# A change to a kernel

A Trainium2 kernel in raw Bass. Each change is traced through the code before it is run; then its result is given, and at the end why.

## The inputs

From the reference program:

~~~python
D_MODEL = 1024
BATCH = 1
SEQ = 1024
DEPTH = 2
DEC_BATCH = 8
DEC_SEQ = 1
PAST_LEN = 2048
PAGE_SIZE = 128
N_A = DEPTH // 2
N_B = DEPTH - N_A
GLA_HEADS = 4
GLA_DK = D_MODEL // 2 // GLA_HEADS
GLA_DV = (3 * D_MODEL // 4) // GLA_HEADS
GLA_QK = GLA_HEADS * GLA_DK
GLA_V = GLA_HEADS * GLA_DV
GLA_RANK = 16
GLA_TAU = 16.0
GLA_CHUNK = 64
HEAD_DIM = 64
DIL_KV_HEADS = 4
DIL_PAIRS = ((128, 1), (512, 4), (2048, 16))
N_GROUPS = len(DIL_PAIRS)
WIN_MAX = max(w for w, _ in DIL_PAIRS)
B_Q = N_GROUPS * DIL_KV_HEADS * HEAD_DIM
B_KV = DIL_KV_HEADS * HEAD_DIM
MEM_TOKENS = 256
MEM_HEADS = 4
MEM_Q = MEM_HEADS * HEAD_DIM
A_SPLITS = [GLA_QK, 2 * GLA_QK, 2 * GLA_QK + GLA_V, 2 * GLA_QK + 2 * GLA_V,
            2 * GLA_QK + 2 * GLA_V + GLA_RANK]
A_IN = 2 * GLA_QK + 2 * GLA_V + GLA_RANK + MEM_Q
A_OUT = GLA_V + MEM_Q
B_IN = B_Q + MEM_Q
B_OUT = B_KV + MEM_Q
D_FF = -(-8 * D_MODEL // (3 * 256)) * 256
ROPE_THETA = 10000.0
EPS = 1e-6
def setup_inputs(seed: int = 0) -> dict:
    key = jax.random.key(seed)
    ks = iter(jax.random.split(key, 32))
    def nrm(shape, scale):
        return jax.random.normal(next(ks), shape, jnp.float32) * scale
    def gain(shape):
        return 1.0 + nrm(shape, 0.05)
    win_rows = min(WIN_MAX, PAST_LEN)
    return {
        "x_prompt": nrm((BATCH, SEQ, D_MODEL), 1.0),
        "x_sample": nrm((DEC_BATCH, DEC_SEQ, D_MODEL), 1.0),
        "state_gla": nrm((N_A, DEC_BATCH, GLA_HEADS, GLA_DK, GLA_DV), 0.5),
        "cache_win_k": nrm((DEC_BATCH, win_rows, DIL_KV_HEADS, HEAD_DIM), 1.0),
        "cache_win_v": nrm((DEC_BATCH, win_rows, DIL_KV_HEADS, HEAD_DIM), 1.0),
        "cache_mem_k": nrm((DEPTH, DEC_BATCH, MEM_TOKENS, MEM_HEADS, HEAD_DIM), 1.0),
        "cache_mem_v": nrm((DEPTH, DEC_BATCH, MEM_TOKENS, MEM_HEADS, HEAD_DIM), 1.0),
        "mem_prompt": nrm((BATCH, MEM_TOKENS, D_MODEL), 1.0),
        "norm1": gain((DEPTH, D_MODEL)),
        "norm2": gain((DEPTH, D_MODEL)),
        "a_w_in": nrm((N_A, D_MODEL, A_IN), D_MODEL ** -0.5),
        "a_w_gate2": nrm((N_A, GLA_RANK, GLA_QK), GLA_RANK ** -0.5),
        "a_b_gate": nrm((N_A, GLA_QK), 0.1),
        "a_g_onorm": gain((N_A, GLA_DV)),
        "a_w_out": nrm((N_A, A_OUT, D_MODEL), A_OUT ** -0.5),
        "kv_norm": gain((D_MODEL,)),
        "w_kv": nrm((D_MODEL, 2 * B_KV), D_MODEL ** -0.5),
        "g_k": gain((HEAD_DIM,)),
        "b_w_in": nrm((N_B, D_MODEL, B_IN), D_MODEL ** -0.5),
        "b_g_q": gain((N_B, HEAD_DIM)),
        "b_w_out": nrm((N_B, B_OUT, D_MODEL), B_OUT ** -0.5),
        "mem_norm": gain((DEPTH, D_MODEL)),
        "w_mem_kv": nrm((DEPTH, D_MODEL, 2 * MEM_Q), D_MODEL ** -0.5),
        "g_mem_q": gain((DEPTH, HEAD_DIM)),
        "g_mem_k": gain((DEPTH, HEAD_DIM)),
        "w_ffn_gu": nrm((DEPTH, D_MODEL, 2 * D_FF), D_MODEL ** -0.5),
        "w_ffn_down": nrm((DEPTH, D_FF, D_MODEL), D_FF ** -0.5),
    }
def setup_inputs(seed=0):
    import zlib
    import numpy as np
    out = dict(_drawn_inputs(seed))
    spreads = {}
    factors = {'b_g_q': 8.0, 'g_mem_q': 8.0}
    for name, (base, spread) in spreads.items():
        noise = np.random.default_rng([zlib.crc32(name.encode()), seed]).standard_normal(out[name].shape)
        drawn = base * np.exp(spread * noise) if base else spread * noise
        out[name] = __import__('jax').numpy.asarray(drawn.astype(out[name].dtype))
    for name, factor in factors.items():
        out[name] = (out[name] * factor).astype(out[name].dtype)
    return out
~~~

## The kernel

This version passes the check below. Parts that the changes do not touch are left out, as marked.

~~~python
from contextlib import ExitStack
import numpy as np
import concourse.bass as bass
from concourse import mybir
F32 = mybir.dt.float32
F32R = mybir.dt.float32r
BF16 = mybir.dt.bfloat16
U8 = mybir.dt.uint8
ACT = mybir.ActivationFunctionType
ALU = mybir.AluOpType
AX = mybir.AxisListType
P = 128
D = 1024
KT = D // P
SEQ, NB = 1024, 8
T = SEQ + NB
CH = T // 3
NCH = 3
MEM = 256
# ... lines 20 to 24 left out
JFF = FF // (2 * P)
EPS = 1e-6
WSLOT = 3
# ... lines 28 to 30 left out
A_M, A_R, A_Q, A_K, A_V, A_G = range(0, 2), (2,), range(3, 7), range(7, 11), range(11, 17), range(17, 23)
# ... lines 32 to 35 left out
U_MEM = 0
# ... lines 37 to 43 left out
G_N1, G_N2, G_KV, G_MN = 0, 16, 32, 40
G_MQ, G_MK, G_Q, G_K, G_ON, G_BIAS = 56, 58, 60, 61, 62, 64
NG = 68
# ... lines 47 to 86 left out
    before = {0: blk - 1 if blk >= 1 else None, 1: blk - 4 if blk >= 4 else None, 2: None}[g]
# ... lines 88 to 94 left out
def trunk_program(nc, x_d, mem_d, w_d, cst_d, lvl_d, tri_d, gain_d, gate2_d, rope_d, state_d,
# ... lines 96 to 98 left out
    with ctx:
        def at(name, shape, offset, dt=F32):
            return nc.alloc_sbuf_tensor_at(name, shape, dt, offset=offset)
        def bank(i):
            return ctx.enter_context(nc.psum_tensor(f"bank{i}", [P, 512], F32))
        def sem(name):
            return ctx.enter_context(nc.semaphore(name))
        ROW = T * 4
        O_W = 16512
        w_raw = at("w_raw", [P, WSLOT, 1024], O_W)
        w_hi = at("w_hi", [P, WSLOT, 1024], O_W + 12288, F32R)
        w_lo = at("w_lo", [P, WSLOT, 1024], O_W + 24576, F32R)
        O_X = O_W + 36864
        x_hi = at("x_hi", [P, KT, T], O_X, F32R)
        x_lo = at("x_lo", [P, KT, T], O_X + KT * ROW, F32R)
        O_H = O_X + 2 * KT * ROW
        h = at("h", [P, KT, T], O_H)
        O_C = O_H + KT * ROW
        cst = at("cst", [P, NCST], O_C)
        ident, ones, head_ones = cst[:, 0:128], cst[:, 128:256], cst[:, 256:384]
# ... lines 119 to 121 left out
        gain = at("gain", [P, NG], O_C + 4128)
        mk_t = at("mk_t", [P, 2, 2, MEM], O_C + 4416)
        mv_t = at("mv_t", [P, 2, 2, MEM], O_C + 8512)
        hsq = at("hsq", [P, 2, CH], O_C + 12608)
        turn_in = at("turn_in", [P, 2, CH], O_C + 15360)
        zero = at("zero", [P, 1], O_C + 18112)
        O_L = O_C + 18144
# ... lines 129 to 134 stand in the diff
        q_a = at("q_a", [P, H, T], O_L)
        k_a = at("k_a", [P, H, T], O_L + 4 * ROW)
        v_tok = at("v_tok", [P, NBLK, H * DV], O_L + 8 * ROW)
        o_a = at("o_a", [P, 6, T], O_L)
        O_V = O_L + 8 * ROW
        mq_a = at("mq_a", [P, 2, T], O_H)
# ... lines 141 to 209 left out
        gate_bufs = [(at("z_0", [P, T], O_H + 5 * ROW + 5120)[:], at("zt_0", [P, T], O_C + 12608)[:])] + [(z, zt[:]) for z in (ring[:, 0], ring[:, 1], at("z_3", [P, T], O_WS + 4096)[:])]
        cks = [at("ck_a", [P, 2, NB, MEM], O_X + 20480), at("ck_b", [P, 2, NB, MEM], O_H)]
        cvs = [[at("cv_a0", [P, NB, MEM], O_X + 49216), at("cv_a1", [P, NB, MEM], O_WS + 8192)],
               [at("cv_b0", [P, NB, MEM], O_H + 16384), at("cv_b1", [P, NB, MEM], O_H)]]
        q_blks = [at("q_blk_a", [P, 2, NB, 32], O_WS + 20480), at("q_blk_b", [P, 2, NB, 32], O_C + 4416)]
        p_blks = [at("p_blk_a", [P, 2, NB, 32], O_WS + 22528), at("p_blk_b", [P, 2, NB, 32], O_C + 8512)]
        dps = [at("dp_a", [P, MEM], O_X + 47168), at("dp_b", [P, MEM], O_C + 3104)]
        dst4s = [at("dst4_a", [P, 4], O_S + 1024), at("dst4_b", [P, 4], O_H + 32768)]
        banks = [bank(i) for i in range(8)]
        mem_bk = banks[7][:, 0:MEM]
        g_spill = nc.dram_tensor("g_spill", [P, 6, T], F32, kind="Internal").ap()
        h_spill = nc.dram_tensor("h_spill", [P, KT, T], F32, kind="Internal").ap()
        s_wg = sem("w_scaled")
        s_w = [sem(f"w_landed{i}") for i in range(WSLOT)]
        s_whi, s_wlo, s_wused = sem("w_hi_made"), sem("w_split"), sem("w_used")
        s_cst, s_gain, s_lvl = sem("constants_landed"), sem("gains_landed"), sem("level_masks_landed")
        s_mem = [sem("mem_landed0"), sem("mem_landed1")]
        s_x = [sem(f"x_landed{c}") for c in range(NCH)]
        s_zero = sem("zero_set")
        s_sq, s_f1, s_fold, s_sum, s_ln, s_rs = sem("squares"), sem("squares_halved"), sem("squares_folded"), sem("square_sums"), sem("logs"), sem("rstds")
        s_xt, s_hi, s_lo = sem("normed"), sem("hi_made"), sem("split")
# ... lines 231 to 237 stand in the diff
        s_spill = [sem("gate_spilled0"), sem("gate_spilled1")]
        s_res = sem("residual_added")
        s_tsq, s_tacc = sem("tile_squares"), sem("tile_squares_added")
        s_sil, s_hid, s_hhi, s_hlo, s_down = (sem(n) for n in ("silu", "hidden", "hidden_hi", "hidden_split", "down_added"))
        s_gate2 = sem("gate2_landed")
        s_z, s_zb, s_zt, s_la, s_bc, s_as, s_be = (sem("gla_" + n) for n in (
            "gates", "gates_kept", "gate_terms", "log_decays", "cumulated", "sample_decays", "block_decays"))
        s_df, s_ex, s_mu, s_ss, s_cp, s_sz, s_kt, s_kv, s_st, s_go, s_oe = (sem("gla_" + n) for n in (
            "exponents", "decays", "decayed", "level_scores", "scores_kept", "scores_cleared", "keys_kept", "updates", "states", "outs", "outs_kept"))
        s_gst, s_sin, s_sout = sem("gla_state_written"), sem("sample_states_landed"), sem("sample_states_written")
        s_prep, s_sx, s_sxk, s_su, s_sn, s_so, s_sst, s_sy = (sem("sample_" + n) for n in (
            "operands_made", "operands_turned", "operands_kept", "updates", "states", "outs", "outs_normed", "outs_gated"))
        s_bs = sem("gla_block_sums")
        s_gland, s_gsmp, s_orm, s_osc, s_otp, s_y, s_chi, s_clo = (sem(n) for n in (
            "gate_landed", "sample_gates_landed", "out_rstds", "out_normed", "outs_turned", "outs_gated", "mix_hi", "mix_split"))
        s_rope, s_rsw, s_rc, s_rs_ = (sem("rope_" + n) for n in ("landed", "swapped", "cos", "sin_and_sum"))
        s_tri_in, s_tri, s_sel, s_ones3, s_kp, s_hsp = (sem(n) for n in (
            "masks_landed", "masks_cast", "head_rows_made", "ones_set", "window_keys_turned", "residual_spilled"))
        s_v3t, s_v3 = sem("window_values_turned"), sem("window_values_kept")
        s_w1, s_m1, s_mt, s_mr, s_nm = (sem("window_" + n) for n in ("scores", "max", "max_turned", "max_rows", "max_negated"))
        s_w2, s_we, s_wo, s_woc, s_wl, s_wor, s_wod = (sem("window_" + n) for n in (
            "key_scores", "exps", "outs", "outs_copied", "sums_copied", "sums_inverted", "outs_scaled"))
        s_wc, s_wpz, s_wqb, s_wkn, s_d1, s_db, s_de, s_dr, s_dp, s_dpn_, s_dpt_, s_dptk_, s_dn, s_dnb_, s_dvn, s_do, s_dok = (
            sem("step_window_" + n) for n in ("cache_landed", "probs_cleared", "queries", "new_keys", "scores", "bias", "exps", "sums_inverted",
                                              "probs", "new_probs", "probs_turned", "probs_kept", "new_apart", "new_spread", "new_values", "outs", "outs_kept"))
        s_h = sem("residual_landed")
        s_cache = sem("cache_landed")
        s_sc, s_mx, s_nb, s_pe, s_ra, s_pn, s_pt, s_ptk, s_po, s_pok = (sem("mem_" + n) for n in (
            "scores", "max", "bias", "exps", "sums_inverted", "probs", "probs_turned", "probs_kept", "outs", "outs_kept"))
        s_qz, s_qb, s_dsc, s_dnb, s_dpe, s_dra, s_dpn, s_dpt, s_dptk, s_dpo, s_dpok = (sem("step_mem_" + n) for n in (
            "cleared", "queries", "scores", "bias", "exps", "sums_inverted", "probs", "probs_turned", "probs_kept", "outs", "outs_kept"))
        NORM_A1, NORM_A2, NORM_KV, NORM_B2 = (1 + 3 * i for i in range(4))
        SQ_A1, SQ_KV = 1, 4
# ... lines 271 to 273 left out
        def norm_bank(n, width):
            return banks[NORM_BANK[n]][:, 0:width]
# ... lines 276 to 335 left out
        HK = KT // 2
        halves_of = (slice(0, HD), slice(HD, P))
        def norm_half(n, half):
            return 2 * n + half
        def tile_ready(eng, mm0, u0, t, c):
            if c < NCH - 1:
                eng.wait_ge(s_mm, mm0 + (3 * c + t if t < 3 else 2 * t + c) + 1)
            else:
                eng.wait_ge(s_wused, u0 + t + 1)
        block = ctx.enter_context(nc.Block())
        @block.sync
        def _(sp):
            def x_in(c):
                sp.dma_start(h[:, :, chunk(c)], x_d[:, :, chunk(c)]).then_inc(s_x[c], 16)
# ... lines 350 to 357 stand in the diff
                        sp.wait_ge(s_wlo, WSLOT * g + (s + 1 - WSLOT))
                        sp.dma_start(w_raw[:, s], w_d[bass.ds(WSLOT * g + s, 1)].rearrange("a p n -> p (a n)")).then_inc(s_w[s], 16)
            def load_unit(u):
                sp.wait_ge(s_wlo, u + 1 - WSLOT)
                sp.dma_start(w_raw[:, u % WSLOT], w_d[u]).then_inc(s_w[u % WSLOT], 16)
            load_unit(3)
# ... lines 364 to 369 left out
            def gates_in(hh):
                half = slice(HD * (hh % 2), HD * (hh % 2) + HD)
# ... lines 372 to 374 left out
            sp.wait_ge(s_wused, U_AIN + NA_IN)
# ... lines 376 to 410 left out
            for u in range(NUNIT // WSLOT * WSLOT, NUNIT):
                sp.wait_ge(s_wlo, u + 1 - WSLOT)
                sp.dma_start(w_raw[:, u % WSLOT], w_d[u]).then_inc(s_w[u % WSLOT], 16)
        @block.gpsimd
        def _(pool):
            def split(s, landed, made, used):
                pool.wait_ge(s_w[s], landed)
                if used is not None:
                    pool.wait_ge(s_wused, used)
                nc.gpsimd.tensor_tensor(w_hi[:, s], w_raw[:, s], zero[:].broadcast_to([P, 1024]), ALU.add).then_inc(s_whi, 1)
                pool.wait_ge(s_whi, made)
                nc.gpsimd.tensor_tensor(w_lo[:, s], w_raw[:, s], w_hi[:, s].bitcast(F32), ALU.subtract).then_inc(s_wlo, 1)
            nc.gpsimd.memset(zero[:], 0.0).then_inc(s_zero, 1)
            pool.wait_ge(s_zero, 1)
            for u in range(W_BY_ACT):
                s = u % WSLOT
                pool.wait_ge(s_whi, u + 1)
                nc.gpsimd.tensor_tensor(w_lo[:, s], w_raw[:, s], w_hi[:, s].bitcast(F32), ALU.subtract).then_inc(s_wlo, 1)
# ... lines 429 to 448 left out
            pool.wait_ge(s_wused, U_AIN + NA_IN)
# ... lines 450 to 483 left out
            def scaled(t):
                u = U_KV + t
                g0 = G_KV if t in B_K or t in B_V else G_N1 + KT
                pool.wait_ge(s_w[u % WSLOT], 16 * (u // WSLOT + 1))
                rows = w_raw[:, u % WSLOT].rearrange("p (k m) -> p k m", k=KT)
                nc.gpsimd.tensor_tensor(rows, rows, gain[:, g0:g0 + KT].unsqueeze(2).broadcast_to([P, KT, P]), ALU.mult).then_inc(s_wg, 1)
            pool.wait_ge(s_gain, 16)
# ... lines 491 to 498 left out
            pool.wait_ge(s_wused, U_KV + NB_IN)
# ... lines 500 to 508 left out
            with pool.Fori((U_KV + NB_IN) // WSLOT, NUNIT // WSLOT) as g:
                for s in range(WSLOT):
                    split(s, 16 * g + 16, WSLOT * g + (s + 1), WSLOT * g + (s + 1 - WSLOT))
            for u in range(NUNIT // WSLOT * WSLOT, NUNIT):
                split(u % WSLOT, 16 * (u // WSLOT + 1), u + 1, u + 1 - WSLOT)
        @block.tensor
        def _(pe):
# ... lines 516 to 522 left out
                    pe.matmul(out, wh, xh, start=(i == 0), stop=False)
                    pe.matmul(out, wh, xl, start=False, stop=False)
                    mm = pe.matmul(out, wl, xh, start=False, stop=(i == n - 1))
                return mm
            def tile_parts(s, cols, nk=KT, base=0, row=0):
                def w(t, k):
# ... lines 529 to 535 stand in the diff
                    pe.wait_ge(s_tsq, 24 if n < NORM_B2 else 48)
                for k in range(nk):
                    src = sq[:, k, 0:width] if n < NORM_A2 or NORM_KV <= n < NORM_B2 else sq[:, ((n - 1) % NCH, SQ_LAST)[k], 0:width]
                    mm = pe.matmul(norm_bank(n, width), ones, src, start=(k == 0), stop=(k == nk - 1))
                mm.then_inc(s_sum, 1)
            def head_sum(i, width):
# ... lines 542 to 545 left out
            def mem_tile(t):
                pe.wait_ge(s_wlo, U_MEM + t + 1)
                middle = None
                if t == 0:
                    pe.wait_ge(s_ml0, 1)
                    middle = s_ml0, 2
                if t == 4:
                    pe.wait_ge(s_lo, 1)
                if t >= 6:
                    pe.wait_ge(s_ev, t - 5)
# ... lines 556 to 571 stand in the diff
                    a = NBLK * L + i
                    pe.wait_ge(s_hn, HN_B if L == 0 else HN_B + 3 * ((P * (i + 1) - 1) // CH) + 2)
                    if a >= 1:
                        pe.wait_ge(s_ptk, 2 * a)
                    if a == 0:
                        pe.wait_ge(s_mvt, 4)
                    for r in range(2):
                        for par in range(2):
                            mm = pe.matmul(banks[3 + par][:, r * MEM:(r + 1) * MEM], mq[halves_of[par], r, i * P:(i + 1) * P],
# ... lines 581 to 602 left out
            def step_product(u0, ev0, norm, n, t, c, between=None):
# ... lines 604 to 606 left out
                if n < 9:
                    pe.wait_ge(s_lo, norm_half(norm + c, 0))
                    middle = s_lo, norm_half(norm + c, 1)
                pe.wait_ge(s_ev, ev0 + max(n - 2, 0))
                mm = product(banks[n % 3][:, 0:CH], tile_parts((u0 + t) % WSLOT, chunk(c)), middle, between)
                mm.then_inc(s_mm if c < NCH - 1 else s_wused, 1)
# ... lines 613 to 624 left out
            for n, (t, c) in enumerate(STEPS_A):
# ... lines 626 to 637 left out
                if 0 <= i < 6:
                    pe.wait_ge(s_ev, 8 + 3 * (A_V[i] + 1))
# ... lines 640 to 683 left out
            def level_scores(hh, l):
# ... lines 685 to 689 left out
                if n == 1:
                    pe.wait_ge(s_ev, 8 + 3 * NA_IN)
# ... lines 692 to 770 left out
            pe.wait_ge(s_ev, 8 + 3 * NA_IN - 1)
# ... lines 772 to 804 left out
            for hh in range(H):
                half = slice(HD * (hh % 2), HD * (hh % 2) + HD)
                c0 = (hh // 2) * P
# ... lines 808 to 902 left out
            for n, (t, c) in enumerate(STEPS_B):
# ... lines 904 to 915 left out
                if n - 1 in ROPE_B:
                    i = ROPE_B.index(n - 1)
                    pe.wait_ge(s_ev, EV_KV + n)
# ... lines 919 to 925 left out
            pe.wait_ge(s_ev, EV_END)
# ... lines 927 to 996 left out
            def values_turned(i):
# ... lines 998 to 1000 left out
                for m in range(2):
                    for t in range(2):
                        c0 = (2 * m + t) * P
# ... lines 1004 to 1093 left out
                    pe.wait_ge(s_wl, 8)
                    pe.wait_ge(s_wod, 5)
                pe.wait_ge(s_clo, A_CLO + 2 * (c + 1))
            mix0 = [(mix_hi0[:, k] if k < 3 else mix_hi3[:, 0], mix_lo0[:, k]) for k in range(4)]
            tiles_product(STEPS_BO, U_BOUT, after_mix, s_res, 24, nk=4, per_unit=2,
                          between=sums_between({14: NORM_B2, 21: NORM_B2 + 1}), first_chunk=mix0)
# ... lines 1100 to 1108 stand in the diff
                act.wait_ge(log_sem, n + 1)
                nc.scalar.activation(out, out, ACT.Exp, scale=-0.5).then_inc(exp_sem, 1)
            def square_half(n, src, half, width):
                if n >= 1:
                    act.wait_ge(s_sum, n)
                k = slice(HK * half, HK * (half + 1))
                nc.scalar.activation(sq[:, k, 0:width], src[:, k], ACT.Square).then_inc(s_sq, 1)
            def chunk_square(c, half):
                act.wait_ge(s_x[c], 16)
                square_half(NORM_A1 + c, h[:, :, chunk(c)], half, CH)
            def unit_hi(u):
                act.wait_ge(s_w[u % WSLOT], 16 * (u // WSLOT + 1))
                if u >= WSLOT:
                    act.wait_ge(s_wused, u + 1 - WSLOT)
                nc.scalar.activation(w_hi[:, u % WSLOT], w_raw[:, u % WSLOT], ACT.Copy).then_inc(s_whi, 1)
            def norm_rstd(n, width):
                act.wait_ge(s_sum, n + 1)
                rstd_of(norm_bank(n, width), norm_bank(n, width), 1.0 / D, s_ln, s_rs, n)
            def norm_hi_half(n, dst, half):
                act.wait_ge(s_xt, norm_half(n, half))
                k = slice(HK * half, HK * (half + 1))
                nc.scalar.activation(dst[:, k], xt[:, k], ACT.Copy).then_inc(s_hi, 1)
            def norm_hi(n, dst):
                for half in range(2):
                    norm_hi_half(n, dst, half)
            def head_square(i, src):
                if i >= 2:
                    act.wait_ge(s_hsum, i - 1)
                nc.scalar.activation(hsq[:, i % 2, 0:src.shape[1]], src, ACT.Square).then_inc(s_hsq, 1)
# ... lines 1138 to 1160 stand in the diff
                    act.wait_ge(s_xt, 1)
                    nc.scalar.activation(x_hi[:, :, T - MEM:T], mem_xt[:, 1], ACT.Copy).then_inc(s_hi, 1)
                if t == 4:
                    norm_rstd(NORM_A1, CH)
                if t == 5:
                    norm_hi_half(NORM_A1, x_hi[:, :, chunk(0)], 0)
                    chunk_square(1, 0)
                    norm_hi_half(NORM_A1, x_hi[:, :, chunk(0)], 1)
                if t == 6:
                    chunk_square(1, 1)
            act.wait_ge(s_ev, 8)
            act.dma_start(mv_d, mv_raw[:]).then_inc(s_out, 16)
            def mem_attention(L, n):
                if n in MEM_AT[L]:
                    a = NBLK * L + MEM_AT[L].index(n)
                    act.wait_ge(s_nb, a + 1)
                    for par in range(2):
                        for r in range(2):
                            j = 2 * par + r
                            head = banks[3 + par][:, r * MEM:(r + 1) * MEM]
# ... lines 1181 to 1191 left out
            def mem_samples(L, part):
# ... lines 1193 to 1196 left out
                if part == 1:
                    act.wait_ge(s_dpt, L + 1)
                    for kt in range(2):
                        nc.scalar.activation(own_blocks(p_blk[:, kt], 2 * NB * 32), own_columns(bk[:, kt * P:(kt + 1) * P]), ACT.Copy).then_inc(s_dptk, 1)
            def gates(hh, part):
                z, temp = gate_bufs[hh]
                for c in range(NCH if part == 0 else 0):
# ... lines 1204 to 1211 left out
                    nc.scalar.activation(z[:, chunk(c)], banks[(3 if hh == 0 else 4) + c][:, 0:CH], ACT.Identity,
                                         bias=gain[:, G_BIAS + hh:G_BIAS + hh + 1]).then_inc(s_zb, 1)
# ... lines 1214 to 1226 left out
            for n, (t, c) in enumerate(STEPS_A):
                rows, scale = P, 1.0
                if t in A_Q:
                    dst, scale = q_a[:, t - A_Q[0], chunk(c)], float(P) ** -0.5
                elif t in A_K:
                    dst = k_a[:, t - A_K[0], chunk(c)]
                elif t in A_V or t in A_G:
                    i = t - A_V[0]
                    dst = ring[:, i % 2, chunk(c)]
# ... lines 1236 to 1239 left out
                elif t in A_R:
                    dst, rows = glr[:, chunk(c)], 16
                else:
                    dst = mq_a[:, t - A_M[0], chunk(c)]
# ... lines 1244 to 1248 left out
                nc.scalar.activation(dst, banks[n % 3][0:rows, 0:CH], ACT.Silu if t in A_G else ACT.Copy, scale=scale).then_inc(s_ev, 1)
                if n < len(HEAD_A):
                    if HN_MK + n >= 4:
                        act.wait_ge(s_ev, 8 + n + 1)
# ... lines 1253 to 1276 left out
                if t in A_G and c == NCH - 1:
                    act.wait_ge(s_ev, 8 + 3 * (t + 1))
                    i = t - A_V[0]
                    act.dma_start(g_spill[:, t - A_G[0]], ring[:, i % 2]).then_inc(s_spill[i % 2], 16)
            act.wait_ge(s_wused, U_AIN + NA_IN)
            act.wait_ge(s_ev, 8 + 3 * NA_IN)
            nc.scalar.preload_act_table_set("natural_log_exp_and_others")
            def keys_kept(hh):
# ... lines 1285 to 1288 left out
                for b in range(2):
                    nc.scalar.activation(k_tok[:, 4 * b:4 * b + 4], banks[2 * (n % 2) + b][:].rearrange("p (j m) -> p j m", j=4), ACT.Copy).then_inc(s_kt, 1)
# ... lines 1291 to 1309 left out
            def sample_kept(r):
# ... lines 1311 to 1318 left out
                nc.scalar.activation(v_one[:, r * DV:(r + 1) * DV], out, ACT.Copy, scale=o_st[:, 1, r:r + 1]).then_inc(s_sst, 1)
            def decays(hh, l):
# ... lines 1321 to 1328 left out
                if l == NLEV:
# ... lines 1330 to 1332 left out
                    nc.scalar.activation(b_sum[:], b_cum[:, P - 1::P], ACT.Copy, scale=1.0 / TAU).then_inc(s_bs, 1)
# ... lines 1334 to 1339 left out
            def between_decays(hh, l):
                if hh == 0:
# ... lines 1342 to 1347 left out
                    if l == 1:
                        act.wait_ge(s_sx, SX_VALUES)
                        nc.scalar.activation(v_one[:, 0:512], banks[4][:], ACT.Copy).then_inc(s_sxk, 1)
                        nc.scalar.activation(v_one[:, 512:768], banks[5][:, 0:256], ACT.Copy).then_inc(s_sxk, 1)
                    if l in (3, 4):
                        mem_samples(0, l - 3)
                    if l == 5:
                        act.wait_ge(s_sx, SX_KEYS)
                        for i in range(2):
                            nc.scalar.activation(k_one[:, 2 * i:2 * i + 2].rearrange("p h m d -> p (h m d)"), banks[4 + i][:], ACT.Copy).then_inc(s_sxk, 1)
# ... lines 1358 to 1385 left out
            mix_hi(slice(0, 3), prompt, o_a[:, 0:3, prompt]).then_inc(s_chi, 1)
            mix_hi(slice(4, 5), prompt, o_a[:, 4:5, prompt]).then_inc(s_chi, 1)
            act.wait_ge(s_sout, 48)
            mix_hi(slice(6, 8), slice(0, T), mq_a[:]).then_inc(s_chi, 1)
# ... lines 1390 to 1394 left out
            for c in range(NCH):
                cols = slice(c * CH, min((c + 1) * CH, SEQ))
                act.wait_ge(s_y, 2 * (H - 1) + (1 if c == 0 else 2))
                op = mix_hi(slice(3, 6, 2), cols, o_a[:, 3:6:2, cols])
                if c == NCH - 1:
                    act.wait_ge(s_sy, 1)
                    op = mix_hi(slice(0, 6), slice(SEQ, T), o_a[:, :, SEQ:T])
# ... lines 1402 to 1406 left out
            act.wait_ge(s_clo, A_CLO)
            act.dma_start(h[:, 0:2], x_d[:, 0:2]).then_inc(s_h, 16)
            def residual_squares(L, order, norm, between):
                for n, (t, c) in enumerate(order):
                    act.wait_ge(s_res, 24 * L + n + 1)
# ... lines 1412 to 1418 stand in the diff
                    for part, c in between.get(n, []):
                        if part == "rstd":
                            norm_rstd(norm + c, CH)
                        else:
                            norm_hi(norm + c, x_hi[:, :, chunk(c)])
            residual_squares(0, STEPS_AO, NORM_A2, {19: [("rstd", 0), ("hi", 0)], 22: [("rstd", 1), ("hi", 1)], 23: [("rstd", 2), ("hi", 2)]})
            def swiglu(L, u0, mm0, late):
                def step(j, first=False, last=False):
                    def at_(base, k):
                        return base if first else k * j + base
                    for f in range(2):
                        for c in range(NCH):
                            if c < NCH - 1:
                                act.wait_ge(s_mm, at_(mm0 + (2 * c + 1 if first and f == 0 else 4 * f + c + 1), MM_FF))
                            else:
                                act.wait_ge(s_wused, at_(u0 + 2 * f + 1, 6))
                            done = 6 * JFF * L + 3 * f + c - 2
                            if done > 0 or not first:
                                act.wait_ge(s_hid, at_(done, 6))
# ... lines 1438 to 1440 left out
                        for c in range(NCH):
# ... lines 1442 to 1444 left out
                            nc.scalar.activation(hid_hi[:, f, chunk(c)], hid[:, c], ACT.Copy).then_inc(s_hhi, 1)
# ... lines 1446 to 1450 left out
            def norm_square(c, halves_=range(2)):
                for half in halves_:
                    act.wait_ge(s_down, 24 * (JFF - 1) + KT * c + HK * (half + 1))
                    act.wait_ge(s_sum, NORM_KV + c)
                    k = slice(HK * half, HK * (half + 1))
                    nc.scalar.activation(sq[:, k], h[:, k, chunk(c)], ACT.Square).then_inc(s_sq, 1)
# ... lines 1457 to 1466 left out
            for n, (t, c) in enumerate(STEPS_B):
                tile_ready(act, MM_KV, U_KV, t, c)
                if n in ROPE_B:
# ... lines 1470 to 1472 left out
                    nc.scalar.activation(turn_in[:, i % 2], banks[n % 3][:, 0:CH], ACT.Copy, scale=gain[:, g:g + 1]).then_inc(s_ev, 1)
                    head_square(HN_B + n, banks[n % 3][:, 0:CH])
                else:
                    nc.scalar.activation(place_b(t, c), banks[n % 3][:, 0:CH], ACT.Copy).then_inc(s_ev, 1)
                    if n < NB_NORM:
                        act.wait_ge(s_ev, EV_KV + n + 1)
# ... lines 1479 to 1502 left out
            act.wait_ge(s_wused, U_KV + NB_IN)
            act.wait_ge(s_ev, EV_END)
# ... lines 1505 to 1514 left out
            for g in range(3):
                nc.scalar.activation(own_blocks(pw_blk[:, g], 3 * NB * 32), own_columns(banks[7][:, g * P:(g + 1) * P]), ACT.Copy).then_inc(s_dptk_, 1)
            for i in range(12):
                g, b = i // 4, i % 4
                act.wait_ge(s_v3t, i + 1)
                nc.scalar.activation(v3[:, g, 2 * b:2 * b + 2].rearrange("p n (t x e) -> p (n t) x e", t=2, e=HD)[:, :, 0::2],
                                     banks[4 + i % 2][:].rearrange("p (n x e) -> p n x e", n=4, e=HD), ACT.Copy).then_inc(s_v3, 1)
            def sums_copied(pair, b):
# ... lines 1523 to 1527 left out
                for x in range(2):
                    nc.scalar.activation(o_rl[halves_of[x], 512 * b:512 * b + 512], banks[4 + 2 * x + b][halves_of[1 - x]], ACT.Copy).then_inc(s_wl, 1)
# ... lines 1530 to 1546 left out
            nc.scalar.activation(mix_hi0[:, 0:2], tok_b[:, :, chunk(0)], ACT.Copy).then_inc(s_chi, 1)
            nc.scalar.activation(mix_hi0[:, 2:3], mq_b[:, 0:1, chunk(0)], ACT.Copy)
            nc.scalar.activation(mix_hi3[:], mq_b[:, 1:2, chunk(0)], ACT.Copy).then_inc(s_chi, 1)
            for c in (1, 2):
                nc.scalar.activation(x_hi[:, 2:4, chunk(c)], mq_b[:, :, chunk(c)], ACT.Copy).then_inc(s_chi, 1)
            sums_copied(1, 1)
            for c in (1, 2):
                act.wait_ge(s_wod, 3 + c)
                nc.scalar.activation(x_hi[:, 0:2, chunk(c)], tok_b[:, :, chunk(c)], ACT.Copy).then_inc(s_chi, 1)
# ... lines 1556 to 1558 left out
                act.wait_ge(s_down, 48 * JFF - KT * (NCH - 1 - c))
                act.dma_start(y_d[:, :, chunk(c)], h[:, :, chunk(c)]).then_inc(s_out, 16)
            act.wait_ge(s_out, 16 * 7)
        @block.vector
        def _(dve):
            def fold(i, n, width):
# ... lines 1565 to 1571 stand in the diff
                dve.wait_ge(s_rs, n + 1)
# ... lines 1573 to 1579 stand in the diff
                for half in range(2 if n else 1):
                    k = slice(HK * half, HK * (half + 1)) if n else slice(0, KT)
                    dve.wait_ge(s_hi, norm_half(n, half) if n else 1)
                    nc.vector.tensor_tensor(dst[:, k], src[:, k], hi[:, k].bitcast(F32), ALU.subtract).then_inc(s_lo, 1)
            def apply_chunk(n, c, g0):
                if n >= 1:
                    dve.wait_ge(s_lo, norm_half(n - 1, 1))
                norm_apply(n, h[:, :, chunk(c)], g0, xt)
            def lo_chunk(n, c):
                norm_lo(n, x_lo[:, :, chunk(c)], x_hi[:, :, chunk(c)], xt[:])
            def head_apply(i, src, g, dst):
                dve.wait_ge(s_hrs, i + 1)
                nc.vector.scalar_tensor_tensor(out=dst, in0=src, scalar=gain[:, g:g + 1], in1=banks[6][:, 0:src.shape[1]],
                                               op0=ALU.mult, op1=ALU.mult).then_inc(s_hn, 1)
# ... lines 1594 to 1608 stand in the diff
            fold(SQ_A1 + 1, NORM_A1 + 1, CH)
            def mem_attention(L, mq, n):
                if n in MEM_AT[L]:
                    a = NBLK * L + MEM_AT[L].index(n)
                    dve.wait_ge(s_sc, a + 1)
                    if a >= 1:
# ... lines 1615 to 1620 left out
                    nc.vector.tensor_scalar(nbias, nmax, HD ** -0.5, None, ALU.mult).then_inc(s_nb, 1)
                if n - 1 in MEM_AT[L]:
# ... lines 1623 to 1630 left out
                    for par in range(2):
                        pair = slice(2 * par, 2 * par + 2)
# ... lines 1633 to 1643 left out
            def cumulate(hh, blocks=range(NBLK)):
                z = gate_bufs[hh][0]
                dve.wait_ge(s_la, hh + 1)
                for b in blocks:
                    cols = slice(b * P, (b + 1) * P)
                    nc.vector.tensor_tensor_scan(b_cums[hh % 2][:, cols], ones, z[:, cols], 0.0, ALU.mult, ALU.add).then_inc(s_bc, 1)
            for n in range(3 * NA_IN):
# ... lines 1651 to 1663 left out
                if n in MEM_TURN:
                    i = MEM_TURN.index(n)
                    dve.wait_ge(s_mvT, i + 1)
                    nc.vector.tensor_copy(mv_t[:, i // 2, i % 2], banks[3 + i % 2][:, 0:MEM]).then_inc(s_mvt, 1)
# ... lines 1668 to 1678 left out
            def mem_samples(L, mq, part):
# ... lines 1680 to 1689 left out
                if part == 1:
# ... lines 1691 to 1693 left out
                    nc.vector.tensor_scalar(dst4[:, 1:2], dst4[:, 0:1], HD ** -0.5, None, ALU.mult).then_inc(s_dnb, 1)
                if part == 2:
# ... lines 1696 to 1698 left out
                    nc.vector.tensor_scalar(dp[:], dp[:], dst4[:, 3:4], None, ALU.mult).then_inc(s_dpn, 1)
                if part == 3:
                    dve.wait_ge(s_dpo, 2 * L + 1)
                    nc.vector.tensor_tensor(dp[:], bk, smp_head.rearrange("p t m -> p (t m)"), ALU.mult).then_inc(s_dpn, 1)
# ... lines 1703 to 1705 left out
            def decayed(hh, l):
                n = NSTEP * hh + l
                dve.wait_ge(s_ex, n + 1)
                if l == NLEV:
                    dve.wait_ge(*((s_go, 2 * hh) if hh >= 1 else (s_dpo, 1)))
                    nc.vector.tensor_tensor(q_dec[:], q_a[:, hh, 0:SEQ], dec[:, n % 3], ALU.mult).then_inc(s_mu, 1)
# ... lines 1712 to 1714 left out
                if l == NLEV + 1:
                    nc.vector.tensor_tensor(dqk[:, n % 2], k_a[:, hh, 0:SEQ], dec[:, n % 3], ALU.mult).then_inc(s_mu, 1)
# ... lines 1717 to 1721 left out
                nc.vector.tensor_tensor(xhi, halves(q_a[:, hh, 0:SEQ], s)[1], ehi, ALU.mult).then_inc(s_mu, 1)
# ... lines 1723 to 1745 left out
            def states(hh, half):
                for b in range(4 * half, 4 * half + 4):
# ... lines 1748 to 1757 left out
                    else:
                        dve.wait_ge(s_st, NBLK * hh + b)
                        nc.vector.scalar_tensor_tensor(out=st[:, b], in0=st[:, b - 1], scalar=b_end[:, b:b + 1], in1=up,
                                                       op0=ALU.mult, op1=ALU.add).then_inc(s_st, 1)
            def sample_states(r):
# ... lines 1763 to 1765 left out
                for b in range(NB):
                    bk = banks[b % 4 if r == H - 1 else 4 + b % 4]
                    nc.vector.scalar_tensor_tensor(out=st_ring[r % 2][:, b], in0=st_ring[r % 2][:, b], scalar=a_smp[:, r, b:b + 1],
                                                   in1=bk[:, (b // 4) * DV:(b // 4 + 1) * DV], op0=ALU.mult, op1=ALU.add).then_inc(s_sn, 1)
            def outs_gated(hh, half):
# ... lines 1771 to 1777 left out
                nc.vector.scalar_tensor_tensor(out=o_a[rows, 4 + hh // 2, cols], in0=banks[5 + 2 * half][rows], scalar=gain[rows, G_ON + 1:G_ON + 2],
                                               in1=g[rows, 1, cols], op0=ALU.mult, op1=ALU.mult).then_inc(s_y, 1)
            dve.wait_ge(s_ev, 8 + 3 * (A_K[-1] + 1))
            dve.wait_ge(s_spill[0], 48)
            decayed(0, 0)
            dve.wait_ge(s_wused, U_AIN + NA_IN)
# ... lines 1784 to 1820 left out
            mix_lo(slice(0, 3), prompt, o_a[:, 0:3, prompt]).then_inc(s_clo, 1)
# ... lines 1822 to 2075 left out
            def scaled(pair, b):
# ... lines 2077 to 2120 left out
    half = i // 64
# ... lines 2122 to 2132 left out
    lvl.append(np.eye(P, dtype=bool))
# ... lines 2134 to 2211 left out
~~~

## The check

Each version is built for the chip and then run in the instruction-level simulator with its race detector on. The run must end, and the outputs must be finite and agree with the reference within bounds. A version can fail by a data race, a semaphore race, a deadlock, NaN or inf, wrong values, a read of memory that it has not written, or a refusal by the build. The simulator fills memory that was never written with NaN and refuses most reads of bytes that still belong to an earlier tile.

## Change 1, to the kernel above

~~~diff
--- before.py
+++ after.py
@@ -129,6 +129,7 @@
         sq = at("sq", [P, KT, CH], O_L)
         xt = at("xt", [P, KT, CH], O_L + 11008)
         mt = at("mt", [P, KT, MEM], O_L + 22016)
+        mem_rstd = at("mem_rstd", [P, MEM], O_C + 12608)
         mk_raw = at("mk_raw", [P, 2, 2, MEM], O_L + 30208)
         mv_raw = at("mv_raw", [P, 2, 2, MEM], O_L + 34304)
         mem_xt = at("mem_xt", [P, 2, KT, MEM], O_L + 38400)
@@ -231,7 +232,7 @@
         s_mm = sem("products")
         s_ev = sem("evacuated")
         s_hsq, s_hsum, s_hln, s_hrs, s_hn = (sem("head_" + n) for n in ("squares", "sums", "logs", "rstds", "normed"))
-        s_mx0, s_mh0, s_ml0 = (sem("mem0_" + n) for n in ("normed", "hi_made", "split"))
+        s_mx0, s_mh0, s_ml0, s_mrs = (sem("mem0_" + n) for n in ("scaled", "hi_made", "split", "rstd_kept"))
         s_mvT, s_mvt = sem("mem_v_turned"), sem("mem_v_kept")
         s_vT, s_vt = sem("v_turned"), sem("v_kept")
         s_out = sem("outputs_written")
@@ -350,8 +351,8 @@
             sp.dma_start(mt[:, 0:HK], mem_d[:, 0:HK]).then_inc(s_mem[0], 16)
             sp.dma_start(w_raw[:, 0], w_d[0]).then_inc(s_w[0], 16)
             sp.dma_start(w_raw[:, 1], w_d[1]).then_inc(s_w[1], 16)
+            sp.dma_start(w_raw[:, 2], w_d[2]).then_inc(s_w[2], 16)
             x_in(0)
-            sp.dma_start(w_raw[:, 2], w_d[2]).then_inc(s_w[2], 16)
             def load_groups(g0, g1):
                 with sp.Fori(g0, g1) as g:
                     for s in range(WSLOT):
@@ -529,7 +530,7 @@
                     return t[:, s, base + k * P:base + (k + 1) * P]
                 return [(w(w_hi, k), w(w_lo, k), x_hi[:, row + k, cols], x_lo[:, row + k, cols]) for k in range(nk)]
             def norm_sum(n, nk, width):
-                pe.wait_ge(s_fold, n)
+                pe.wait_ge(*((s_fold, n - 1) if n > NORM_A1 else (s_sq, 2 * SQ_A1 + 2)))
                 if norm_before(n) is not None:
                     pe.wait_ge(s_xt, norm_half(norm_before(n), 1))
                 if n in (NORM_A2 + 2, NORM_B2 + 2):
@@ -556,16 +557,19 @@
                 li, c0 = t // 4, T - 2 * MEM
                 mm = product(banks[t % 6][:, 0:MEM], tile_parts((U_MEM + t) % WSLOT, slice(c0 + li * MEM, c0 + (li + 1) * MEM)), middle)
                 mm.then_inc(s_wused, 1)
-            pe.wait_ge(s_cst, 16)
-            for k in range(KT):
-                if k % HK == 0:
-                    pe.wait_ge(s_sq, k // HK + 1)
-                mm = pe.matmul(norm_bank(0, MEM), ones, sq[:, k, 0:MEM], start=(k == 0), stop=(k == KT - 1))
-            mm.then_inc(s_sum, 1)
+            def mem_sum():
+                pe.wait_ge(s_cst, 16)
+                for k in range(KT):
+                    if k % HK == 0:
+                        pe.wait_ge(s_sq, k // HK + 1)
+                    mm = pe.matmul(norm_bank(0, MEM), ones, sq[:, k, 0:MEM], start=(k == 0), stop=(k == KT - 1))
+                mm.then_inc(s_sum, 1)
             for t in range(8):
                 mem_tile(t)
+                if t == 0:
+                    mem_sum()
                 if t == 4:
-                    norm_sum(NORM_A1, 2, CH)
+                    norm_sum(NORM_A1, KT, CH)
             def mem_attention(L, mq, n):
                 if n in MEM_AT[L]:
                     i = MEM_AT[L].index(n)
@@ -1100,9 +1104,9 @@
             swiglu(1, NORM_B2, U_FFB, None)
         @block.scalar
         def _(act):
+            act.dma_start(gain[:], gain_d).then_inc(s_gain, 16)
             act.dma_start(mt[:, HK:KT], mem_d[:, HK:KT]).then_inc(s_mem[1], 16)
             act.dma_start(cst[:], cst_d).then_inc(s_cst, 16)
-            act.dma_start(gain[:], gain_d).then_inc(s_gain, 16)
             nc.scalar.preload_act_table_set("natural_log_exp_and_others")
             def rstd_of(bank_, out, scale, log_sem, exp_sem, n):
                 nc.scalar.activation(out, bank_, ACT.Ln, scale=scale, bias=EPS).then_inc(log_sem, 1)
@@ -1138,23 +1142,29 @@
             def head_rstd(i, width):
                 act.wait_ge(s_hsum, i + 1)
                 rstd_of(banks[6][:, 0:width], banks[6][:, 0:width], 1.0 / HD, s_hln, s_hrs, i)
+            def mem_hi(half):
+                act.wait_ge(s_mx0, half + 1)
+                k = slice(HK * half, HK * (half + 1))
+                nc.scalar.activation(x_hi[:, k, T - 2 * MEM:T - MEM], mem_xt[:, 0, k], ACT.Copy).then_inc(s_mh0, 1)
+            mem_hi(0)
+            unit_hi(0)
+            mem_hi(1)
             for half in range(2):
                 act.wait_ge(s_mem[half], 16)
                 square_half(0, mt, half, MEM)
-            unit_hi(0)
+            unit_hi(1)
+            unit_hi(2)
             norm_rstd(0, MEM)
-            unit_hi(1)
-            for half in range(2):
-                act.wait_ge(s_mx0, half + 1)
-                k = slice(HK * half, HK * (half + 1))
-                nc.scalar.activation(x_hi[:, k, T - 2 * MEM:T - MEM], mem_xt[:, 0, k], ACT.Copy).then_inc(s_mh0, 1)
-            unit_hi(2)
+            act.wait_ge(s_rs, 1)
+            nc.scalar.activation(mem_rstd[:], norm_bank(0, MEM), ACT.Copy).then_inc(s_mrs, 1)
             chunk_square(0, 0)
             for t in range(8):
-                li, j = t // 4, t % 4
-                dst = mk_raw[:, li, j] if j < 2 else mv_raw[:, li, j - 2]
-                act.wait_ge(s_wused, U_MEM + t + 1)
-                nc.scalar.activation(dst, banks[t % 6][:, 0:MEM], ACT.Copy).then_inc(s_ev, 1)
+                if t >= 4:
+                    li, j = t // 4, t % 4
+                    dst = mk_raw[:, li, j] if j < 2 else mv_raw[:, li, j - 2]
+                    act.wait_ge(s_wused, U_MEM + t + 1)
+                    act.wait_ge(s_ev, 4)
+                    nc.scalar.activation(dst, banks[t % 6][:, 0:MEM], ACT.Copy).then_inc(s_ev, 1)
                 unit_hi(t + WSLOT)
                 if t == 0:
                     chunk_square(0, 1)
@@ -1412,7 +1422,7 @@
                     if n >= 5 and order[n - 5][0] > 0:
                         t0, c0 = order[n - 5]
                         if n - 5 == last_added(order, c0):
-                            act.wait_ge(s_fold, norm + c0)
+                            act.wait_ge(s_fold, norm + c0 - 1)
                         else:
                             act.wait_ge(s_tacc, added_before(order, 3 * KT) * L + added_before(order, n - 4))
                     nc.scalar.activation(sq[:, c] if t == 0 else sq[:, 3 + n % 5], h[:, t, chunk(c)], ACT.Square).then_inc(s_tsq, 1)
@@ -1565,7 +1575,7 @@
                 v = sq[:, :, 0:width]
                 dve.wait_ge(s_sq, 2 * i + 2)
                 nc.vector.tensor_tensor(v[:, 0:4], v[:, 0:4], v[:, 4:8], ALU.add).then_inc(s_f1, 1)
-                dve.wait_ge(s_f1, i)
+                dve.wait_ge(s_f1, i - 1)
                 nc.vector.tensor_tensor(v[:, 0:2], v[:, 0:2], v[:, 2:4], ALU.add).then_inc(s_fold, 1)
             def norm_apply(n, src, g0, dst, done=s_xt):
                 w = src.shape[2]
@@ -1573,7 +1583,7 @@
                 for k in range(KT):
                     op = nc.vector.scalar_tensor_tensor(out=dst[:, k], in0=src[:, k], scalar=gain[:, g0 + k:g0 + k + 1],
                                                         in1=norm_bank(n, w), op0=ALU.mult, op1=ALU.mult)
-                    if k == HK - 1 and (n or done is s_mx0):
+                    if k == HK - 1 and n:
                         op.then_inc(done, 1)
                 op.then_inc(done, 1)
             def norm_lo(n, dst, hi, src):
@@ -1594,15 +1604,25 @@
             dve.wait_ge(s_gain, 16)
             for half in range(2):
                 dve.wait_ge(s_mem[half], 16)
-            norm_apply(0, mt, G_MN, mem_xt[:, 0], s_mx0)
+                for k in range(HK * half, HK * (half + 1)):
+                    op = nc.vector.tensor_scalar(mem_xt[:, 0, k], mt[:, k], gain[:, G_MN + k:G_MN + k + 1], None, ALU.mult)
+                op.then_inc(s_mx0, 1)
             first, second = slice(T - 2 * MEM, T - MEM), slice(T - MEM, T)
             for half in range(2):
                 k = slice(HK * half, HK * (half + 1))
                 dve.wait_ge(s_mh0, half + 1)
                 nc.vector.tensor_tensor(x_lo[:, k, first], mem_xt[:, 0, k], x_hi[:, k, first].bitcast(F32), ALU.subtract).then_inc(s_ml0, 1)
             norm_apply(0, mt, G_MN + KT, mem_xt[:, 1])
+            def mem_kept(t):
+                dst = mk_raw[:, 0, t] if t < 2 else mv_raw[:, 0, t - 2]
+                dve.wait_ge(s_wused, U_MEM + t + 1)
+                nc.vector.tensor_tensor(dst, banks[t][:, 0:MEM], mem_rstd[:], ALU.mult).then_inc(s_ev, 1)
+            dve.wait_ge(s_mrs, 1)
+            mem_kept(0)
+            mem_kept(1)
             norm_lo(0, x_lo[:, :, second], x_hi[:, :, second], mem_xt[:, 1])
-            fold(SQ_A1, NORM_A1, CH)
+            mem_kept(2)
+            mem_kept(3)
             dve.wait_ge(s_x[0], 16)
             apply_chunk(NORM_A1, 0, G_N1)
             lo_chunk(NORM_A1, 0)
~~~

### Trace

1. Hunks in order:
 - `mem_rstd`, [128,256] F32, is placed at O_C + 12608.
 - `s_mrs` is added.
 - On SP, the load of `w_raw[:, 2]` moves ahead of `x_in(0)`.
 - `norm_sum` waits on `s_fold, n - 1`, or on `s_sq` 4 for NORM_A1.
 - PE runs `mem_sum()` after tile 0 and calls `norm_sum(NORM_A1, KT, CH)`.
 - On ACT, the gain DMA goes first; `mem_hi`, unit 0, the squares and units 1 and 2 are reordered; the rstd is copied to `mem_rstd`; tiles 0 to 3 are no longer evacuated here.
 - `residual_squares` and `fold` have their counts lowered by one.
 - `norm_apply` increments mid-way only for `n`.
 - On DVE, the memory is scaled by gain only, `mem_kept(0..3)` evacuates, and the first fold is removed.

2. `mem_rstd` covers O_C + 12608 to 13632, which is part of `hsq` (12608 to 15360). Could a head square overwrite it before `mem_kept(3)` reads it? ACT passes `act.wait_ge(s_ev, 8)` after the tile loop. Four of those eight come from `mem_kept` on DVE and four from ACT tiles 4 to 7. The printed calls of `head_square` stand after that wait. `zt_0` is used later still. The only writer before the reads is the ACT copy, and `s_mrs` covers it.

3. SP loads: `w_raw[:, 2]` still increments `s_w[2]` by 16, and `x_in(0)` still increments `s_x[0]`. Only issue order changes. The gain DMA likewise keeps its `s_gain`.

4. Fold counts. The first fold is now `fold(SQ_A1 + 1, NORM_A1 + 1, CH)`, with i = 2, n = 2. It waits for `s_sq` 6, makes `s_f1` 1, waits for i - 1 = 1, and makes `s_fold` 1. `norm_sum(2)` waits for n - 1 = 1. With i = 3, `s_f1` is 2. SQ_KV = 4 would be the third such fold, needing 3. A wait of `norm + c0` on `s_fold` becomes one less, consistently. Other users of `s_fold` would be in left-out lines; none is printed.

5. NORM_A1 without its fold: `s_sq` 4 is the memory's two halves plus both halves of chunk 0. PE then sums eight slices `sq[:, k, 0:width]`, since n = 1 < NORM_A2. The total equals the folded sum. Could `sq` be overwritten during it? `chunk_square(1, 0)` waits in `square_half` for `s_sum` 2, which this sum sets. That closes it.

6. Start-up order as a possible cycle. DVE passes gain and `s_mem[0]`, does four `tensor_scalar` ops, and sets `s_mx0` to 1; half two makes 2. ACT `mem_hi(0)` sets `s_mh0` 1, `unit_hi(0)` sets `s_whi` 1, and `mem_hi(1)` sets `s_mh0` 2. DVE makes both `x_lo` halves, so `s_ml0` is 2. Pool makes `s_wlo` 1. PE runs tile 0, then `mem_sum`, whose `s_sq` 2 comes from ACT squares waiting on nothing from PE. `s_sum` 1 frees `norm_rstd(0)`, then `s_rs` 1, `s_mrs` 1 and DVE's `norm_apply`. No cycle appears.

7. Continuing: ACT at t = 0 does `unit_hi(3)` with `s_wused` 1, then `chunk_square(0, 1)`, then waits for `s_xt` 1, which the n = 0 `norm_apply` sets once at its end. DVE does `mem_kept(0)` and `(1)`, needing `s_wused` 1 and 2; units 1 and 2 are already split. `norm_lo` needs `s_hi` 1 from t = 0. PE tile 4 needs `s_lo` 1, set after it. `mem_kept(2)` and `(3)` need `s_wused` 3 and 4. ACT at t = 4 waits for `s_wused` 5 and `s_ev` 4. All can be met.

8. `s_ev` has two incrementing engines. Could a wait be met by the wrong one? DVE makes 1 to 4 in tile order, and ACT waits for `s_ev` 4 before each of its own increments, so 5 to 8 are ACT's. PE tile 6 rewrites bank 0 after `s_ev` 1 and tile 7 rewrites bank 1 after `s_ev` 2, exactly `mem_kept(0)` and `(1)`.

9. Values. Layer 0's product now uses `mt` times gain, and `mem_kept` multiplies by `mem_rstd`, which varies by column (token) and is equal on every partition because `ones` made the sum. The factor commutes with the contraction over D. Layer 1 keeps `norm_apply` and a plain copy. The PSUM operand of `mem_kept` is a single one, `banks[t]`, with `mem_rstd` in SBUF, which is legal on VectorE.

10. Bank of norm 0. ACT's copy of `norm_bank(0, MEM)` and DVE's `norm_apply(0, mt, G_MN + KT, ...)` both start at `s_rs` 1; DVE waits for `s_mrs` only afterwards. Do they conflict? They are two reads by different engines of one bank, with no order between them, and DVE is likely parked there already. The Trainium skill's PSUM page says ScalarE and VectorE reading one bank × quadrant at once raises `PSUM_COLLISION` on the chip. No write is involved, so no byte depends on the order; whether the simulator's detector counts two reads is not settled by any printed line.

11. Is a later write to that bank ordered after ACT's read? `s_xt` 1 does not imply it, but PE reaches `norm_sum(NORM_A1)` only past tile 4's `s_lo` 1, and DVE issues that `norm_lo` after `s_mrs` 1. `NORM_BANK` is left out, but tiles 4 and 5 and the next sums are all behind this wait. Tiles 1 to 3 now run during these reads. They also could run beside the layer-1 `norm_apply` before the change, as nothing printed held them, so the norm bank is none of banks 1 to 3.

12. `mk_raw` and `mv_raw` begin at O_L + 30208, where `mt` ends (22016 + 8192), so `mem_kept` does not touch `mt`. Their readers stand behind `s_ev` 8.

13. Weighing: counts, cycles and values all close. The riskiest new access is ACT's copy of `norm_bank(0)`; against later writes it is closed by `dve.wait_ge(s_mrs, 1)` before `norm_lo`. The unordered pair of reads in step 10 remains the one exposure, as a bank conflict. As no data hazard follows from it, a pass is forecast, with that conflict as the main alternative.

Verdict before the run: it passes the check (chance of passing: 66 in 100).

### Result

The version failed with a data race.

~~~text
PsumBankConflict: PSUM bank conflict (core 0): Activation READ(bank6) and the earlier DVE READ(bank6) both use PSUM bank 6, partitions 0-31, and nothing orders them: the earlier instruction is DVE instruction #18 and engine Activation is only synchronized with DVE instructions through #10.
Prior Instruction I-11785 : DVE TensorScalarPtr out=[dt.float32@mem_xt_68_set+3840:[[4096, 128], [1, 256]]] in=[dt.float32@mt_64_set+1792:[[2048, 128], [1, 256]], dt.float32@gain_56_set+55:[[68, 128], [1, 1]], dt.float32@bank6_set:[[512, 128], [1, 256]]] op0=AluOpType.mult reverse0=False op1=AluOpType.mult reverse1=False apply_transpose=False is_tensor_scalar_addr=False is_scalar_tensor_tensor=True is_tensor_tensor_scan=False negate_second_output=False  update:S[normed]++1
Current Instruction I-10037 : ACT Activation wait:S[rstds]>=1 out=[dt.float32@mem_rstd_65_set:[[256, 128], [1, 256]]] in=[dt.float32@bank6_set:[[512, 128], [1, 256]], 0, 1, 0] func=ActivationFunctionType.Copy  update:S[mem0_rstd_kept]++1
~~~

## Trying a fix

Step 10 found this pair. The Activation READ is the copy into `mem_rstd`; DVE #18 is the k = 7 read of bank 6 in `norm_apply(0, mt, G_MN + KT, ...)`; `s_ml0` orders only through #10. A repair can order them; waiting for `s_mrs` before `norm_apply` does.

~~~diff
--- before.py
+++ after.py
@@ -1613,4 +1613,5 @@
                 dve.wait_ge(s_mh0, half + 1)
                 nc.vector.tensor_tensor(x_lo[:, k, first], mem_xt[:, 0, k], x_hi[:, k, first].bitcast(F32), ALU.subtract).then_inc(s_ml0, 1)
+            dve.wait_ge(s_mrs, 1)
             norm_apply(0, mt, G_MN + KT, mem_xt[:, 1])
             def mem_kept(t):
@@ -1618,5 +1619,4 @@
                 dve.wait_ge(s_wused, U_MEM + t + 1)
                 nc.vector.tensor_tensor(dst, banks[t][:, 0:MEM], mem_rstd[:], ALU.mult).then_inc(s_ev, 1)
-            dve.wait_ge(s_mrs, 1)
             mem_kept(0)
             mem_kept(1)
~~~

All eight bank 6 reads by DVE now follow ACT's copy, and `mem_kept` still follows the same wait. The copy needs `s_rs` 1, hence tile 0 and `s_ml0` 2, which DVE makes before the moved wait, so no cycle forms. No count changes. The remaining risk is a second fault that this early stop hid, chiefly among the lowered `s_fold` counts, whose other users are partly left out. Chance of passing: 84 in 100.

The patched version passed the check.

The run confirms that no reported conflict or race remains and that the lowered `s_fold` counts hold in the check; the patched version was not run on a chip. The patch cures the fault by ordering the two readers. It gives up the overlap of the copy with DVE's layer 1 `norm_apply`, which now starts later in the order. The reverse order, with ACT waiting for `s_xt` 1 before its copy, would be another repair; it was not run.

## Why change 1 failed

Two engines' accesses to one PSUM bank and quadrant need an order between them, reads included. The rule comes from the message and from the Trainium skill's PSUM page: overlapping ScalarE and VectorE reads raise `PSUM_COLLISION` and mostly return wrong data. Before the change, ACT's last access to the norm bank here was the Exp that sets `s_rs`, so DVE read alone. On a chip the two reads collide if they overlap in time, and can then return wrong data; the version was not run there.

The trace in hindsight. Step 10 found the exact pair and cited the right rule, then set it aside: "whether the simulator's detector counts two reads is not settled by any printed line". The check's own list did not say that, but it does fail data races, and the skill states that colliding reads return wrong data. "No write is involved, so no byte depends on the order" contradicts that page. Step 13 repeated the error with "no data hazard follows from it". The two waits on `s_rs` 1, with the `s_mrs` wait after `norm_apply`, were enough to forecast a bank conflict.

Step 11 holds: nothing printed kept tiles 1 to 3 from running beside layer 1's `norm_apply` before the change, and the bank in the message is not one that those tiles use. Step 4's view of other `s_fold` users rests on unprinted lines, as it says.

To carry over. When a change adds an engine's read or write of a PSUM bank, check that semaphores order it with every other engine's access to that bank and quadrant, reads included; a shared wait on the producer does not order the two readers.
